# A change to a kernel

A Trainium2 kernel in Tile. Each change is traced through the code before it is run; then its result is given, and at the end why.

## The inputs

From the reference program:

~~~python
D_MODEL = 1024
BATCH = 1
SEQ = 512
DEPTH = 1
MEM_LEN = 256
CHUNK = 128
A_GROUPS = 8
A_WIDTH = D_MODEL
A_GROUP_DIM = A_WIDTH // A_GROUPS
SB_HEADS = 8
SB_HEAD_DIM = D_MODEL // SB_HEADS
SB_WIDTH = SB_HEADS * SB_HEAD_DIM
Q_BLOCK = 128
MEM_HEADS = 4
MEM_HEAD_DIM = 128
MEM_WIDTH = MEM_HEADS * MEM_HEAD_DIM
N_EXPERTS = 64
TOP_K = 8
N_GROUPS = 8
TOPK_GROUPS = 4
EXPERT_HIDDEN = 256
SHARED_HIDDEN = 256
ROUTED_SCALE = 2.5
MOE_BLOCK = 256
LN_EPS = 1e-5
ALPHA = (2 * DEPTH) ** 0.25
BETA = (8 * DEPTH) ** -0.25
IN_WIDTH = 2 * A_WIDTH + 3 * SB_WIDTH + 2 * D_MODEL
kernel_name = "hybrid_gmlp_stickbreak_mem_moe_deepnorm"
_drawn_inputs = setup_inputs
def setup_inputs(seed: int = 0) -> dict:
    key = jax.random.key(seed)
    ks = jax.random.split(key, 32)
    f32 = jnp.float32
    def nrm(k, shape, scale):
        return jax.random.normal(k, shape, f32) * scale
    return {
        "x": nrm(ks[0], (BATCH, SEQ, D_MODEL), 1.0),
        "mem": nrm(ks[1], (BATCH, MEM_LEN, D_MODEL), 1.0),
        "ln_in_g": 1.0 + nrm(ks[2], (D_MODEL,), 0.02),
        "ln_in_b": nrm(ks[3], (D_MODEL,), 0.02),
        "w_in": nrm(ks[4], (DEPTH, D_MODEL, IN_WIDTH), D_MODEL ** -0.5),
        "b_in": nrm(ks[5], (DEPTH, IN_WIDTH), 0.02),
        "ln_v_g": 1.0 + nrm(ks[6], (DEPTH, A_WIDTH), 0.02),
        "ln_v_b": nrm(ks[7], (DEPTH, A_WIDTH), 0.02),
        "w_spatial": nrm(ks[8], (DEPTH, A_GROUPS, CHUNK, CHUNK), CHUNK ** -0.5),
        "b_spatial": 1.0 + nrm(ks[9], (DEPTH, A_GROUPS, CHUNK), 0.02),
        "w_out": nrm(ks[10], (DEPTH, D_MODEL, D_MODEL), BETA * D_MODEL ** -0.5),
        "ln1_g": 1.0 + nrm(ks[11], (DEPTH, D_MODEL), 0.02),
        "ln1_b": nrm(ks[12], (DEPTH, D_MODEL), 0.02),
        "w_mem_q": nrm(ks[13], (DEPTH, D_MODEL, MEM_WIDTH), D_MODEL ** -0.5),
        "w_mem_kv": nrm(ks[14], (DEPTH, D_MODEL, 2 * MEM_WIDTH), D_MODEL ** -0.5),
        "w_mem_o": nrm(ks[15], (DEPTH, MEM_WIDTH, D_MODEL), BETA * MEM_WIDTH ** -0.5),
        "ln2_g": 1.0 + nrm(ks[16], (DEPTH, D_MODEL), 0.02),
        "ln2_b": nrm(ks[17], (DEPTH, D_MODEL), 0.02),
        "w_router": nrm(ks[18], (DEPTH, D_MODEL, N_EXPERTS), D_MODEL ** -0.5),
        "router_bias": nrm(ks[19], (DEPTH, N_EXPERTS), 0.01),
        "w_exp_gate": nrm(ks[20], (DEPTH, N_EXPERTS, D_MODEL, EXPERT_HIDDEN), D_MODEL ** -0.5),
        "w_exp_up": nrm(ks[21], (DEPTH, N_EXPERTS, D_MODEL, EXPERT_HIDDEN), D_MODEL ** -0.5),
        "w_exp_down": nrm(ks[22], (DEPTH, N_EXPERTS, EXPERT_HIDDEN, D_MODEL), BETA * EXPERT_HIDDEN ** -0.5),
        "w_sh_gate": nrm(ks[23], (DEPTH, D_MODEL, SHARED_HIDDEN), D_MODEL ** -0.5),
        "w_sh_up": nrm(ks[24], (DEPTH, D_MODEL, SHARED_HIDDEN), D_MODEL ** -0.5),
        "w_sh_down": nrm(ks[25], (DEPTH, SHARED_HIDDEN, D_MODEL), BETA * SHARED_HIDDEN ** -0.5),
        "ln3_g": 1.0 + nrm(ks[26], (DEPTH, D_MODEL), 0.02),
        "ln3_b": nrm(ks[27], (DEPTH, D_MODEL), 0.02),
    }
def setup_inputs(seed=0):
    import zlib
    import numpy as np
    out = dict(_drawn_inputs(seed))
    spreads = {}
    factors = {'ln_v_g': 3.783, 'ln_v_b': 4.184, 'b_spatial': 4.178, 'ln3_g': 2.801, 'ln3_b': 3.118}
    for name, (base, spread) in spreads.items():
        noise = np.random.default_rng([zlib.crc32(name.encode()), seed]).standard_normal(out[name].shape)
        drawn = base * np.exp(spread * noise) if base else spread * noise
        out[name] = __import__('jax').numpy.asarray(drawn.astype(out[name].dtype))
    for name, factor in factors.items():
        out[name] = (out[name] * factor).astype(out[name].dtype)
    return out
~~~

## The kernel

This version passes the check below.

~~~python
from contextlib import ExitStack
from itertools import chain
import concourse.bass as bass
import concourse.tile as tile
from concourse import mybir
from concourse.masks import make_identity
from concourse._compat import with_exitstack
FT = mybir.dt.float32
FR = mybir.dt.float32r
BF = mybir.dt.bfloat16
I32 = mybir.dt.int32
AF = mybir.ActivationFunctionType
OP = mybir.AluOpType
PSUM = bass.MemoryType.PSUM
DRAM = bass.MemoryType.DRAM
T = 512
D = 1024
KC = 8
NCH = 4
H = 8
MH = 4
ML = 256
NE = 64
EH = 256
ALPHA = 2.0 ** 0.25
EPS = 1e-5
SCALE = 128.0 ** -0.5
NEG = -1e30
def _pairs(first, last, part):
    out, e, owed = [], first, 0.0
    while e < last - 1:
        if owed >= 1.0:
            out.append(e)
            owed -= 2.0 * (1.0 - part)
            e += 2
        else:
            owed += part
            e += 1
    return out
RA, RP = 3, 7
PAIRS = _pairs(4, 62, 0.55)
@with_exitstack
def decoder_layer(ctx: ExitStack, tc: tile.TileContext, I, out, dbg=None):
    nc = tc.nc
    dbg = dbg or {}
    cp = ctx.enter_context(tc.tile_pool(name="cp", bufs=1, reuse_waits="tile"))
    wq = ctx.enter_context(tc.tile_pool(name="wq", bufs=4, reuse_waits="tile"))
    pp = ctx.enter_context(tc.tile_pool(name="pp", bufs=1, space=PSUM))
    dp = ctx.enter_context(tc.tile_pool(name="dp", bufs=1, space=DRAM))
    sm = ctx.enter_context(tc.tile_pool(name="sm", bufs=4, reuse_waits="tile"))
    wr = ctx.enter_context(tc.tile_pool(name="wr", bufs=1, reuse_waits="tile"))
    ring = Ring(wr, 4)
    xx = ctx.enter_context(tc.tile_pool(name="xx", bufs=1, reuse_waits="tile"))
    xp_ctx = ctx.enter_context(ExitStack())
    xp = xp_ctx.enter_context(tc.tile_pool(name="xp", bufs=1, reuse_waits="tile"))
    x2d = dp.tile([T, D], FT, name="x2d")
    accs = [dp.tile([T, D], FT, name="acc%d" % i) for i in range(2)]
    x2dv = x2d.rearrange("(c t) d -> t c d", t=128)
    accv = [a.rearrange("(c t) d -> t c d", t=128) for a in accs]
    def accps(i=None):
        return pp.tile([128, 512], FT, name="acc", tag="a", bufs=4)
    def trps():
        return pp.tile([128, 512], FT, name="trp", tag="b", bufs=2)
    def zps():
        return pp.tile([128, 512], FT, name="zp", tag="c", bufs=2)
    idf = cp.tile([128, 128], FT, name="idf")
    make_identity(nc, idf)
    mhalf = cp.tile([128, 1], FT, name="mhalf")
    nc.vector.memset(mhalf, -0.5)
    def bcast(src, n):
        return bass.AP(tensor=src.tensor, offset=src.offset, ap=[[0, 128], [1, n]])
    def split(hi, lo, src):
        return nc.scalar.copy(hi, src), nc.vector.tensor_sub(lo, src, hi.bitcast(FT))
    def mm3(ps, s, m, start, stop):
        nc.tensor.matmul(ps, s[0], m[0], start=start, stop=False)
        nc.tensor.matmul(ps, s[0], m[1], start=False, stop=False)
        nc.tensor.matmul(ps, s[1], m[0], start=False, stop=stop)
    def wpieces(view, K, N):
        per = min(K, 2048 // N)
        kk = max(1, 1024 // N)
        raw = []
        for k0 in range(0, K, per):
            raw.append(ring.tile([128, per, N]))
            nc.sync.dma_start(raw[-1], view[:, k0:k0 + per])
        for k0, r in zip(range(0, K, per), raw):
            for k1 in range(0, per, kk):
                hi = wq.tile([128, kk, N], FR, name="whi", tag="h")
                lo = wq.tile([128, kk, N], FR, name="wlo", tag="l")
                split(hi, lo, r[:, k1:k1 + kk])
                for j in range(kk):
                    yield k0 + k1 + j, (hi[:, j], lo[:, j])
    def resident(view, K, N):
        return [w for _, w in wpieces(view, K, N)]
    def ln_load(g, b):
        gt = xx.tile([128, D], FT, name="lng", tag="t0")
        bt = xx.tile([128, D], FT, name="lnb", tag="t1")
        nc.sync.dma_start(gt, bcast(g, D))
        nc.sync.dma_start(bt, bcast(b, D))
        return gt, bt
    def layer_norm(dst, src, gb):
        st = sm.tile([128, 2, 6], FT, name="st", tag="st")
        for j in range(2):
            nc.vector.bn_stats(st[:, j], src[:, j * 512:(j + 1) * 512])
        mv = sm.tile([128, 2], FT, name="mv", tag="mv")
        nc.vector.bn_aggr(mv, st)
        rs = sm.tile([128, 1], FT, name="rs", tag="rs")
        nc.vector.tensor_scalar(rs, mv[:, 1:2], EPS, None, op0=OP.add)
        nc.gpsimd.tensor_tensor(rs, rs, mhalf, op=OP.pow)
        nc.vector.scalar_tensor_tensor(dst, src, mv[:, 0:1], gb[0], op0=OP.subtract, op1=OP.mult)
        nc.vector.scalar_tensor_tensor(dst, dst, rs, gb[1], op0=OP.mult, op1=OP.add)
    xTh = xp.tile([128, KC, T], FR, name="xTh", tag="xTh")
    xTl = xp.tile([128, KC, T], FR, name="xTl", tag="xTl")
    X = [xx.tile([128, D], FT, name="X%d" % c, tag="x%d" % c) for c in range(NCH)]
    def residual(c, n0, ps, sums):
        sl = X[c][:, n0:n0 + 512]
        nc.vector.scalar_tensor_tensor(sl, sl, ALPHA, ps, op0=OP.mult, op1=OP.add,
                                       accum_out=sums[:, c, n0 // 512:n0 // 512 + 1])
    def norm_in(c, gb, junk):
        nm = sm.tile([128, 1], FT, name="nm", tag="nm")
        nc.scalar.activation(junk, X[c], AF.Identity, accum_out=nm)
        nc.vector.tensor_scalar(nm, nm, -1.0 / D, None, op0=OP.mult)
        norm_tail(c, nm, gb, junk)
    def residual_norm(c, sums, gb, junk):
        nm = sm.tile([128, 1], FT, name="nm", tag="nm")
        nc.vector.tensor_scalar(nm, sums[:, c, 0:1], sums[:, c, 1:2], -1.0 / D, op0=OP.add, op1=OP.mult)
        return norm_tail(c, nm, gb, junk)
    def norm_tail(c, nm, gb, junk):
        sq = sm.tile([128, 1], FT, name="sq", tag="sq")
        nc.scalar.activation(junk, X[c], AF.Square, bias=nm, accum_out=sq)
        nc.vector.tensor_scalar(sq, sq, 1.0 / D, EPS, op0=OP.mult, op1=OP.add)
        nc.gpsimd.tensor_tensor(sq, sq, mhalf, op=OP.pow)
        nc.vector.scalar_tensor_tensor(X[c], X[c], nm, gb[0], op0=OP.add, op1=OP.mult)
        return nc.vector.scalar_tensor_tensor(X[c], X[c], sq, gb[1], op0=OP.mult, op1=OP.add)
    def xs(k, c):
        return xTh[:, k, c * 128:(c + 1) * 128], xTl[:, k, c * 128:(c + 1) * 128]
    def xm(k):
        return xTh[:, k], xTl[:, k]
    def transpose_split(hi, lo, src, c):
        sv = src.rearrange("t (p k) -> t k p", k=KC)
        for k0 in range(0, KC, 4):
            ps = trps().rearrange("p (k t) -> p k t", k=4)
            for k in range(4):
                nc.tensor.transpose(ps[:, k], sv[:, k0 + k], idf)
            sl = (slice(None), slice(k0, k0 + 4), slice(c * 128, (c + 1) * 128))
            last = split(hi[sl], lo[sl], ps)
        return last
    Kf = xx.tile([128, MH, ML], FT, name="Kf", tag="t2")
    Vf = xx.tile([128, 2, 512], FT, name="Vf", tag="t3")
    xv = I["x"][0].rearrange("(c t) d -> t c d", t=128)
    with tc.tile_pool(name="pk", bufs=1, reuse_waits="tile") as pk:
        mth = pk.tile([128, KC, ML], FR, name="mth")
        mtl = pk.tile([128, KC, ML], FR, name="mtl")
        mts = []
        w_kv = I["w_mem_kv"][0].rearrange("(p k) n -> p k n", k=KC)
        for c in range(2):
            mt = pk.tile([128, D], FT, name="mt", tag="mt", bufs=2)
            nc.sync.dma_start(mt, I["mem"][0, c * 128:(c + 1) * 128])
            mts.append(mt)
        for c in range(2):
            on_act, on_dve = transpose_split(mth, mtl, mts[c], c)
        wk = wpieces(w_kv[:, :, 0:512], KC, 512)
        with tc.issue_after(on_act.ins), tc.issue_after(on_dve.ins):
            w0 = next(wk)
        for c in range(NCH):
            nc.sync.dma_start(X[c], xv[:, c])
        gb = ln_load(I["ln_in_g"], I["ln_in_b"])
        junk = pk.tile([128, D], FT, name="junk")
        brow = pk.tile([56, 128], FT, name="brow")
        acc = [accps() for _ in range(MH)]
        for k, w in chain([w0], wk):
            if k == 4:
                nc.sync.dma_start(brow, I["b_in"][0].rearrange("(j p) -> j p", p=128))
            for j in range(MH):
                js = slice(j * 128, (j + 1) * 128)
                mm3(acc[j][:, 0:ML], (w[0][:, js], w[1][:, js]), (mth[:, k], mtl[:, k]), k == 0, k == KC - 1)
        for j in range(MH):
            nc.scalar.copy(Kf[:, j], acc[j][:, 0:ML])
        bps = zps()
        nc.tensor.transpose(bps[:, 0:56], brow, idf[0:56, 0:56])
        bcol = cp.tile([128, 56], FT, name="bcol")
        nc.vector.tensor_copy(bcol, bps[:, 0:56])
        for c in range(NCH):
            norm_in(c, gb, junk)
            transpose_split(xTh, xTl, X[c], c)
        acc = [accps() for _ in range(2)]
        for k, w in wpieces(w_kv[:, :, 512:1024], KC, 512):
            for c in range(2):
                cs = slice(c * 128, (c + 1) * 128)
                mm3(acc[c], (mth[:, k, cs], mtl[:, k, cs]), w, k == 0, k == KC - 1)
        for c in range(2):
            nc.scalar.copy(Vf[:, c], acc[c])
    w_in = I["w_in"][0].rearrange("(p k) n -> p k n", k=KC)
    def proj_tok(view, N, evac):
        acc = [accps() for _ in range(NCH)]
        for k, w in wpieces(view, KC, N):
            for c in range(NCH):
                mm3(acc[c][:, 0:N], xs(k, c), w, k == 0, k == KC - 1)
        for c in range(NCH):
            evac(c, acc[c][:, 0:N])
    def proj_feat(view, N, evac):
        nb = N // 128
        acc = [accps() for _ in range(nb)]
        for k, w in wpieces(view, KC, N):
            for j in range(nb):
                s = (w[0][:, j * 128:(j + 1) * 128], w[1][:, j * 128:(j + 1) * 128])
                mm3(acc[j], s, xm(k), k == 0, k == KC - 1)
        for j in range(nb):
            evac(j, acc[j])
    nmask = cp.tile([128, 128], FT, name="nmask")
    nc.vector.memset(nmask, 0.0)
    nc.gpsimd.affine_select(nmask, nmask, pattern=[[-1, 128]], base=0, channel_multiplier=1,
                            compare_op=OP.is_gt, fill=NEG)
    ones = cp.tile([128, 1], FT, name="ones")
    nc.vector.memset(ones, 1.0)
    yp_ctx = ctx.enter_context(ExitStack())
    yq = yp_ctx.enter_context(tc.tile_pool(name="yq", bufs=1, reuse_waits="tile"))
    Y = [yq.tile([128, T], FT, name="Y%d" % h, tag="y%d" % h) for h in range(H)]
    with tc.tile_pool(name="pb", bufs=1, reuse_waits="tile") as pb:
        ATh = pb.tile([128, NCH, T], FR, name="ATh")
        ATl = pb.tile([128, NCH, T], FR, name="ATl")
        nc.vector.memset(ATh[:, 3, 256:384].bitcast(FT), 0.0)
        nc.vector.memset(ATl[:, 3, 256:384].bitcast(FT), 0.0)
        def fm_split(tag, base, dst):
            def evac(j, ps):
                hi = pb.tile([128, T], FR, name=tag + "h", tag=tag + "h", bufs=2)
                lo = pb.tile([128, T], FR, name=tag + "l", tag=tag + "l", bufs=2)
                b = bcol[:, base + j:base + j + 1]
                nc.scalar.activation(hi, ps, AF.Identity, bias=b)
                nc.vector.scalar_tensor_tensor(lo, ps, b, hi.bitcast(FT), op0=OP.add, op1=OP.subtract)
                dst.append((hi, lo))
            return evac
        def attend(h, q, k, v):
            for i in range(NCH):
                n = 128 * (i + 1)
                nn = max(n, 256)
                tq = slice(i * 128, n)
                zp = zps()
                mm3(zp[:, 0:nn], (q[0][:, tq], q[1][:, tq]), (k[0][:, 0:nn], k[1][:, 0:nn]), True, True)
                nc.vector.tensor_tensor(zp[:, tq], zp[:, tq], nmask, op=OP.add)
                be = pb.tile([128, T], FT, name="be", tag="be", bufs=2)
                sy = pb.tile([128, T + 1], FT, name="sy", tag="sy", bufs=1)
                qq = pb.tile([128, T], FT, name="qq", tag="qq", bufs=1)
                nc.scalar.activation(be[:, 0:n], zp[:, 0:n], AF.Sigmoid, scale=SCALE)
                nc.scalar.activation(sy[:, 0:n], zp[:, 0:n], AF.Sigmoid, scale=-SCALE)
                nc.vector.memset(sy[:, n:n + 1], 1.0)
                nc.vector.tensor_tensor_scan(qq[:, 0:n][:, ::-1], sy[:, 1:n + 1][:, ::-1], ones.to_broadcast([128, n]),
                                             1.0, op0=OP.mult, op1=OP.mult)
                nc.vector.tensor_tensor(be[:, 0:n], be[:, 0:n], qq[:, 0:n], op=OP.mult)
                ps = trps().rearrange("p (j t) -> p j t", j=4)
                for j in range(i + 1):
                    nc.tensor.transpose(ps[:, j], be[:, j * 128:(j + 1) * 128], idf)
                split(ATh[:, 0:i + 1, tq], ATl[:, 0:i + 1, tq], ps[:, 0:i + 1])
            yp = zps()
            for j in range(NCH):
                t0 = min(128 * j, 256)
                mm3(yp[:, t0:T], (v[0][:, j], v[1][:, j]), (ATh[:, j, t0:T], ATl[:, j, t0:T]),
                    j == 0, j == NCH - 1)
            nc.vector.tensor_tensor(Y[h], Y[h], yp, op=OP.mult)
        for hp in range(H // 2):
            c0 = hp * 256
            qs, ks = [], []
            proj_feat(w_in[:, :, 2 * D + c0:2 * D + c0 + 256], 256, fm_split("q", 16 + 2 * hp, qs))
            proj_feat(w_in[:, :, 3 * D + c0:3 * D + c0 + 256], 256, fm_split("k", 24 + 2 * hp, ks))
            vh = pb.tile([128, NCH, 256], FR, name="vh", tag="vh")
            vl = pb.tile([128, NCH, 256], FR, name="vl", tag="vl")
            bvb = pb.tile([128, 256], FT, name="bvb", tag="bvb", bufs=2)
            nc.scalar.dma_start(bvb, bcast(I["b_in"][0, 4 * D + c0:4 * D + c0 + 256], 256))
            def v_evac(c, ps):
                nc.vector.tensor_tensor(ps, ps, bvb, op=OP.add)
                split(vh[:, c], vl[:, c], ps)
            proj_tok(w_in[:, :, 4 * D + c0:4 * D + c0 + 256], 256, v_evac)
            def gate_evac(j, ps):
                h = 2 * hp + j
                nc.scalar.activation(Y[h], ps, AF.Sigmoid, bias=bcol[:, 48 + h:49 + h])
            proj_feat(w_in[:, :, 6 * D + c0:6 * D + c0 + 256], 256, gate_evac)
            for j in range(2):
                dl = slice(j * 128, (j + 1) * 128)
                attend(2 * hp + j, qs[j], ks[j], (vh[:, :, dl], vl[:, :, dl]))
    up_ctx = ctx.enter_context(ExitStack())
    up = up_ctx.enter_context(tc.tile_pool(name="up", bufs=1, reuse_waits="tile"))
    U = [up.tile([128, T], FT, name="U%d" % h, tag="u%d" % h) for h in range(H)]
    with tc.tile_pool(name="pa", bufs=1, reuse_waits="tile") as pa:
        V = pa.tile([128, NCH, D], FT, name="V")
        bva = pa.tile([128, D], FT, name="bva")
        nc.scalar.dma_start(bva, bcast(I["b_in"][0, D:2 * D], D))
        bsp = pa.tile([128, H, 128], FT, name="bsp")
        nc.scalar.dma_start(bsp.rearrange("p g t -> p (g t)"), bcast(I["b_spatial"][0], D))
        wsp = pa.tile([128, H, 128], FT, name="wsp")
        nc.scalar.dma_start(wsp, I["w_spatial"][0].rearrange("g t s -> t g s"))
        gbv = ln_load(I["ln_v_g"], I["ln_v_b"])
        def v_block(n0):
            def evac(c, ps):
                sl = V[:, c, n0:n0 + 512]
                nc.vector.tensor_tensor(sl, ps, bva[:, n0:n0 + 512], op=OP.add)
                nc.scalar.activation(sl, sl, AF.Gelu)
            proj_tok(w_in[:, :, D + n0:D + n0 + 512], 512, evac)
        def u_block(n0):
            def evac(j, ps):
                h = n0 // 128 + j
                nc.scalar.activation(U[h], ps, AF.Gelu, bias=bcol[:, h:h + 1])
            proj_feat(w_in[:, :, n0:n0 + 512], 512, evac)
        v_block(0)
        v_block(512)
        wT = pa.tile([128, H, 128], FT, name="wT")
        for g in range(H):
            nc.gpsimd.affine_select(wsp[:, g], wsp[:, g], pattern=[[-1, 128]], base=0,
                                    channel_multiplier=1, compare_op=OP.is_ge, fill=0.0)
        for g0 in range(0, H, 4):
            ps = trps().rearrange("p (k t) -> p k t", k=4)
            for g in range(4):
                nc.tensor.transpose(ps[:, g], wsp[:, g0 + g], idf)
            nc.vector.tensor_copy(wT[:, g0:g0 + 4], ps)
        for c in range(NCH):
            layer_norm(V[:, c], V[:, c], gbv)
        u_block(0)
        u_block(512)
        for g in range(H):
            ps = zps().rearrange("p (c t) -> p c t", c=NCH)
            for c in range(NCH):
                nc.tensor.matmul(ps[:, c], V[:, c, g * 128:(g + 1) * 128], wT[:, g],
                                 start=True, stop=True)
            tm = pa.tile([128, NCH, 128], FT, name="tm", tag="tm", bufs=2)
            nc.vector.tensor_tensor(tm, ps, bsp[:, g][:, None, :].to_broadcast([128, NCH, 128]), op=OP.add)
            uv = U[g].rearrange("p (c t) -> p c t", c=NCH)
            nc.vector.tensor_tensor(uv, uv, tm, op=OP.mult)
    w2x = ctx.enter_context(tc.tile_pool(name="w2x", bufs=1, side="right", reuse_waits="tile"))
    kv_ctx = ctx.enter_context(ExitStack())
    kvp = kv_ctx.enter_context(tc.tile_pool(name="kvp", bufs=1, side="right", reuse_waits="tile"))
    KTh = kvp.tile([128, MH, ML], FR, name="KTh")
    KTl = kvp.tile([128, MH, ML], FR, name="KTl")
    Vl = kvp.tile([128, 2, 512], FR, name="Vl")
    with tc.tile_pool(name="pm", bufs=1, reuse_waits="tile") as pm:
        gb1 = ln_load(I["ln1_g"], I["ln1_b"])
        M = []
        def ga_block(n0):
            def evac(j, ps):
                h = n0 // 128 + j
                sg = pm.tile([128, T], FT, name="sg", tag="sg", bufs=2)
                nc.scalar.activation(sg, ps, AF.Sigmoid, bias=bcol[:, 40 + h:41 + h])
                nc.vector.tensor_tensor(sg, sg, U[h], op=OP.mult)
                nc.vector.tensor_tensor(sg, sg, Y[h], op=OP.add)
                M.append((up.tile([128, T], FR, name="Mh%d" % h, tag="u%d" % h),
                          yq.tile([128, T], FR, name="Ml%d" % h, tag="y%d" % h)))
                split(*M[h], sg)
                if "mT" in dbg:
                    nc.sync.dma_start(dbg["mT"][h * 128:(h + 1) * 128], sg)
            proj_feat(w_in[:, :, 5 * D + n0:5 * D + n0 + 512], 512, evac)
        ga_block(0)
        ga_block(512)
        split(KTh, KTl, Kf)
        Vh = xx.tile([128, 2, 512], FR, name="Vh", tag="t2")
        split(Vh, Vl, Vf)
        w_out = I["w_out"][0].rearrange("(k p) n -> p k n", p=128)
        sums = pm.tile([128, NCH, 2], FT, name="sums")
        junk = pm.tile([128, D], BF, name="junk")
        acc = [accps() for _ in range(NCH)]
        for k, w in wpieces(w_out[:, :, 0:512], KC, 512):
            for c in range(NCH):
                cs = slice(c * 128, (c + 1) * 128)
                mm3(acc[c], (M[k][0][:, cs], M[k][1][:, cs]), w, k == 0, k == KC - 1)
        for c in range(NCH):
            residual(c, 0, acc[c], sums)
        wo = resident(w_out[:, :, 512:1024], KC, 512)
        for c in range(NCH):
            cs = slice(c * 128, (c + 1) * 128)
            ps = accps()
            for k in range(KC):
                mm3(ps, (M[k][0][:, cs], M[k][1][:, cs]), wo[k], k == 0, k == KC - 1)
            residual(c, 512, ps, sums)
            residual_norm(c, sums, gb1, junk)
            transpose_split(xTh, xTl, X[c], c)
    up_ctx.close()
    yp_ctx.close()
    if "x1" in dbg:
        [nc.sync.dma_start(dbg["x1"][c * 128:(c + 1) * 128], X[c]) for c in range(NCH)]
    ring.add(w2x, 2)
    rp_ctx = ctx.enter_context(ExitStack())
    rt = rp_ctx.enter_context(tc.tile_pool(name="rt", bufs=1, reuse_waits="tile"))
    iota1 = cp.tile([128, 128], FT, name="iota1")
    nc.gpsimd.iota(iota1, pattern=[[1, 128]], base=1, channel_multiplier=0,
                   allow_small_or_imprecise_dtypes=True)
    posm = cp.tile([128, NCH, NE], FT, name="posm")
    PL = 5
    pay = cp.tile([128, NCH, NE, PL], BF, name="pay")
    cnt = cp.tile([128, NE], FT, name="cnt")
    wroh = rt.tile([128, KC, NE], FR, name="wroh")
    wrol = rt.tile([128, KC, NE], FR, name="wrol")
    rb = rt.tile([128, NE], FT, name="rb")
    nc.scalar.dma_start(rb, bcast(I["router_bias"], NE))
    before = rt.tile([128, 128], BF, name="before")
    nc.vector.memset(before, 1.0)
    nc.gpsimd.affine_select(before, before, pattern=[[1, 128]], base=0, channel_multiplier=-1,
                            compare_op=OP.is_gt, fill=0.0)
    onesb = rt.tile([128, 128], BF, name="onesb")
    nc.vector.memset(onesb, 1.0)
    nc.gpsimd.iota(pay[:, :, :, 0], pattern=[[0, NCH], [0, NE]], base=0, channel_multiplier=1,
                   allow_small_or_imprecise_dtypes=True)
    nc.gpsimd.iota(pay[:, :, :, 1], pattern=[[128, NCH], [0, NE]], base=-1024, channel_multiplier=0,
                   allow_small_or_imprecise_dtypes=True)
    Mb = rt.tile([128, NCH, NE], BF, name="Mb")
    W = rt.tile([128, NCH, NE], FT, name="W")
    G12 = rt.tile([128, NCH, 12], FT, name="G12")
    nc.vector.memset(G12, NEG)
    g8 = rt.tile([128, NCH, 8], FT, name="g8")
    def route(c0):
        cc = slice(c0, c0 + 2)
        ts = slice(c0 * 128, c0 * 128 + 256)
        lT = zps()[0:NE, 0:256]
        for k in range(KC):
            mm3(lT, (wroh[:, k], wrol[:, k]), (xTh[:, k, ts], xTl[:, k, ts]), k == 0, k == KC - 1)
        lTs = rt.tile([NE, 256], FT, name="lTs")
        nc.scalar.copy(lTs, lT)
        lg = zps()[:, 0:2 * NE].rearrange("p (c e) -> p c e", c=2)
        for i in range(2):
            nc.tensor.transpose(lg[:, i], lTs[:, i * 128:(i + 1) * 128], idf[0:NE, 0:NE])
        sc = rt.tile([128, 2, NE], FT, name="sc")
        nc.scalar.activation(sc, lg, AF.Sigmoid)
        se = rt.tile([128, 2, NE], FT, name="se")
        nc.vector.tensor_tensor(se, sc, rb[:, None, :].to_broadcast([128, 2, NE]), op=OP.add)
        m8 = rt.tile([128, 2, 8, 8], FT, name="m8")
        for i in range(2):
            for g in range(8):
                nc.vector.max(m8[:, i, g], se[:, i, g * 8:(g + 1) * 8])
        nc.vector.tensor_tensor(G12[:, cc, 0:8], m8[:, :, :, 0], m8[:, :, :, 1], op=OP.add)
        for i in range(2):
            nc.vector.max(g8[:, c0 + i], G12[:, c0 + i, 0:8])
        nc.vector.memset(g8[:, cc, 4:8], NEG)
        gr = rt.tile([128, 2, 12], FT, name="gr")
        for i in range(2):
            nc.vector.match_replace(gr[:, i], g8[:, c0 + i], G12[:, c0 + i], -NEG)
        gk = rt.tile([128, 2, 8], FT, name="gk")
        nc.vector.tensor_scalar(gk, gr[:, :, 0:8], -NEG, NEG, op0=OP.is_lt, op1=OP.mult)
        sev = se.rearrange("p c (g e) -> p (c g) e", g=8)
        gkv = gk.rearrange("p c g -> p (c g)")
        nc.vector.tensor_tensor(sev, sev, gkv[:, :, None].to_broadcast([128, 16, 8]), op=OP.add)
        t8 = rt.tile([128, 2, 8], FT, name="t8")
        su = rt.tile([128, 2], FT, name="su2")
        for i in range(2):
            nc.vector.max(t8[:, i], se[:, i])
            nc.vector.match_replace(se[:, i], t8[:, i], se[:, i], -NEG)
        nc.vector.tensor_scalar(Mb[:, cc], se, -NEG, None, op0=OP.is_ge)
        for i in range(2):
            nc.vector.scalar_tensor_tensor(W[:, c0 + i], se[:, i], -NEG, sc[:, i], op0=OP.is_ge, op1=OP.mult,
                                           accum_out=su[:, i:i + 1])
        nc.vector.reciprocal(su, su)
        nc.vector.scalar_tensor_tensor(W[:, cc], W[:, cc], 2.5, su[:, :, None].to_broadcast([128, 2, NE]),
                                       op0=OP.mult, op1=OP.mult)
        nc.vector.tensor_copy(pay[:, cc, :, 2], W[:, cc])
        nc.vector.tensor_tensor(W[:, cc], W[:, cc], pay[:, cc, :, 2], op=OP.subtract)
        nc.vector.tensor_copy(pay[:, cc, :, 3], W[:, cc])
        nc.vector.tensor_tensor(pay[:, cc, :, 4], W[:, cc], pay[:, cc, :, 3], op=OP.subtract)
    with tc.tile_pool(name="pc", bufs=1, reuse_waits="tile") as pc:
        gb2 = ln_load(I["ln2_g"], I["ln2_b"])
        wro = pc.tile([128, KC, NE], FT, name="wro")
        nc.scalar.dma_start(wro, I["w_router"][0].rearrange("(p k) n -> p k n", k=KC))
        split(wroh, wrol, wro)
        sums = pc.tile([128, NCH, 2], FT, name="sums")
        junk = pc.tile([128, D], BF, name="junk")
        QTh = pc.tile([128, MH, T], FR, name="QTh")
        QTl = pc.tile([128, MH, T], FR, name="QTl")
        wqm = resident(I["w_mem_q"][0].rearrange("(p k) n -> p k n", k=KC), KC, 512)
        def mem_q(hf, j):
            hs = slice(hf * 256, (hf + 1) * 256)
            js = slice(j * 128, (j + 1) * 128)
            ps = accps()[:, 0:256]
            for k in range(KC):
                mm3(ps, (wqm[k][0][:, js], wqm[k][1][:, js]), (xTh[:, k, hs], xTl[:, k, hs]),
                    k == 0, k == KC - 1)
            nc.scalar.activation(QTh[:, j, hs], ps, AF.Copy, scale=-SCALE)
            nc.vector.scalar_tensor_tensor(QTl[:, j, hs], ps, -SCALE, QTh[:, j, hs].bitcast(FT),
                                           op0=OP.mult, op1=OP.subtract)
        def softmax(hf, h):
            exs = []
            for c in range(2):
                cs = slice(hf * 256 + c * 128, hf * 256 + (c + 1) * 128)
                zp = zps()
                mm3(zp[:, 0:ML], (QTh[:, h, cs], QTl[:, h, cs]), (KTh[:, h], KTl[:, h]), True, True)
                mx = sm.tile([128, 1], FT, name="mx", tag="mx")
                nc.vector.tensor_reduce(out=mx, in_=zp[:, 0:ML], op=OP.min, axis=mybir.AxisListType.X)
                ex = pc.tile([128, ML], FT, name="ex", tag="ex", bufs=3)
                su = sm.tile([128, 1], FT, name="su", tag="su")
                nc.scalar.activation(ex, zp[:, 0:ML], AF.Exp, scale=-1.0, bias=mx, accum_out=su)
                nc.vector.reciprocal(su, su)
                nc.vector.tensor_scalar(ex, ex, su, None, op0=OP.mult)
                exs.append(ex)
            return exs
        def weights_T(exs):
            PTh = pc.tile([128, 2, 256], FR, name="PTh", tag="PTh", bufs=2)
            PTl = pc.tile([128, 2, 256], FR, name="PTl", tag="PTl", bufs=2)
            ps = trps().rearrange("p (j t) -> p j t", j=2)
            for c in range(2):
                for j in range(2):
                    nc.tensor.transpose(ps[:, j, c * 128:(c + 1) * 128], exs[c][:, j * 128:(j + 1) * 128], idf)
            split(PTh, PTl, ps)
            return PTh, PTl
        def values(hf, h, P):
            hs = slice(hf * 256, (hf + 1) * 256)
            op = accps()[:, 0:256]
            ds_ = slice(h * 128, (h + 1) * 128)
            for j in range(2):
                mm3(op, (Vh[:, j, ds_], Vl[:, j, ds_]), (P[0][:, j], P[1][:, j]), j == 0, j == 1)
            split(QTh[:, h, hs], QTl[:, h, hs], op)
        def mem_o(c, n0):
            cs = slice(c * 128, (c + 1) * 128)
            ps = accps()
            for k in range(MH):
                w = (wo[k][0][:, n0:n0 + 512], wo[k][1][:, n0:n0 + 512])
                mm3(ps, (QTh[:, k, cs], QTl[:, k, cs]), w, k == 0, k == MH - 1)
            residual(c, n0, ps, sums)
        def norm(c):
            last = residual_norm(c, sums, gb2, junk)
            nc.scalar.dma_start(x2dv[:, c], X[c])
            return last
        def finish(c):
            transpose_split(xTh, xTl, X[c], c)
            ax = pc.tile([128, D], FT, name="ax", tag="ax", bufs=1)
            nc.scalar.activation(ax, X[c], AF.Copy, scale=ALPHA)
            nc.scalar.dma_start(accv[0][:, c], ax)
        for j in range(MH - 1):
            mem_q(0, j)
        fill = [lambda j=j: mem_q(1, j) for j in range(MH)]
        wo = []
        def load_wo():
            wo.extend(resident(I["w_mem_o"][0].rearrange("(k p) n -> p k n", p=128), MH, D))
        fill2 = [lambda: mem_o(0, 0), lambda: (mem_o(0, 512), norm(0)),
                 lambda: mem_o(1, 0), lambda: (mem_o(1, 512), norm(1))]
        fill += fill2
        heads = [(hf, h) for hf in range(2) for h in range(MH)]
        z = softmax(*heads[0])
        mem_q(0, MH - 1)
        for i, (hf, h) in enumerate(heads):
            P = weights_T(z)
            if i + 1 < len(heads):
                z = softmax(*heads[i + 1])
            fill[i]()
            values(hf, h, P)
            if i == MH - 1:
                load_wo()
        finish(0)
        mem_o(2, 0)
        mem_o(2, 512)
        norm(2)
        finish(1)
        mem_o(3, 0)
        mem_o(3, 512)
        last = norm(3)
        with tc.issue_after(last.ins):
            route(0)
        finish(2)
        finish(3)
        route(2)
    if "x2" in dbg:
        [nc.sync.dma_start(dbg["x2"][c * 128:(c + 1) * 128], X[c]) for c in range(NCH)]
    if "W" in dbg:
        nc.sync.dma_start(dbg["W"].rearrange("(c t) e -> t c e", t=128), W)
    pps = zps()
    for c in range(NCH):
        o = pps[:, c * NE:(c + 1) * NE]
        nc.tensor.matmul(o, before, Mb[:, c], start=True, stop=c == 0)
        for cc in range(c):
            nc.tensor.matmul(o, onesb, Mb[:, cc], start=False, stop=cc == c - 1)
    nc.vector.scalar_tensor_tensor(posm, pps[:, 0:NCH * NE].rearrange("p (c e) -> p c e", c=NCH), 1.0, Mb,
                                   op0=OP.add, op1=OP.mult)
    cps = zps()
    for c in range(NCH):
        nc.tensor.matmul(cps[:, 0:NE], onesb, Mb[:, c], start=c == 0, stop=c == NCH - 1)
    nc.vector.tensor_copy(cnt, cps[:, 0:NE])
    def shared():
        with tc.tile_pool(name="sh", bufs=1, reuse_waits="tile") as sh:
            HTh = sh.tile([128, 2, T], FR, name="HTh")
            HTl = sh.tile([128, 2, T], FR, name="HTl")
            wsg = resident(I["w_sh_gate"][0].rearrange("(p k) n -> p k n", k=KC), KC, EH)
            wsu = resident(I["w_sh_up"][0].rearrange("(p k) n -> p k n", k=KC), KC, EH)
            for hf in range(2):
                hs = slice(hf * 256, (hf + 1) * 256)
                for j in range(2):
                    js = slice(j * 128, (j + 1) * 128)
                    pg, pu = accps()[:, 0:256], accps()[:, 0:256]
                    for w, ps in ((wsg, pg), (wsu, pu)):
                        for k in range(KC):
                            mm3(ps, (w[k][0][:, js], w[k][1][:, js]), (xTh[:, k, hs], xTl[:, k, hs]),
                                k == 0, k == KC - 1)
                    SG = sh.tile([128, 256], FT, name="SG", tag="SG", bufs=2)
                    nc.scalar.activation(SG, pg, AF.Silu)
                    nc.vector.tensor_tensor(SG, SG, pu, op=OP.mult)
                    split(HTh[:, j, hs], HTl[:, j, hs], SG)
            stage = xp.tile([128, NCH, D], FT, name="stage", tag="xTh")
            with tc.issue_after(mark[0].ins):
                for c in range(NCH):
                    hi = xx.tile([128, D], FR, name="Xh%d" % c, tag=("t0", "t2", "x0", "x2")[c])
                    if c < NCH - 1:
                        lo = xx.tile([128, D], FR, name="Xl%d" % c, tag=("t1", "t3", "x1")[c])
                    else:
                        lo = xp.tile([128, D], FR, name="lo", tag="xTl")
                    split(hi, lo, X[c])
                    xhl.append((hi, lo))
                t = xx.tile([128, D], FR, name="Xl3", tag="x3")
                nc.scalar.copy(t, lo)
                xhl[-1] = (hi, t)
            wsd = resident(I["w_sh_down"][0].rearrange("(k p) n -> p k n", p=128), 2, D)
            for c in range(NCH):
                cs = slice(c * 128, (c + 1) * 128)
                ys = stage[:, c]
                for n0 in (0, 512):
                    ps = accps()
                    for k in range(2):
                        w = (wsd[k][0][:, n0:n0 + 512], wsd[k][1][:, n0:n0 + 512])
                        mm3(ps, (HTh[:, k, cs], HTl[:, k, cs]), w, k == 0, k == 1)
                    nc.scalar.copy(ys[:, n0:n0 + 512], ps)
                nc.scalar.dma_start(accv[1][:, c], ys)
    kv_ctx.close()
    w2a = ctx.enter_context(tc.tile_pool(name="w2a", bufs=1, side="right", reuse_waits="tile"))
    ea = ctx.enter_context(tc.tile_pool(name="ea", bufs=2, side="right", reuse_waits="tile"))
    late = []
    mark = [None]
    xgs = []
    for i in range(4):
        t = ea.tile([128, D], FT, name="xg%d" % i, tag="xg%d" % i, bufs=1)
        nc.gpsimd.memset(t, 0.0)
        xgs.append(t)
    def gather(idx):
        xg = xgs.pop(0)
        nc.gpsimd.indirect_dma_start(out=xg, out_offset=None, in_=x2d,
                                     in_offset=bass.IndirectOffsetOnAxis(ap=idx, axis=0),
                                     bounds_check=T - 1, oob_is_err=False)
        return xg
    def load_gu(gate_v, up_v):
        halves = []
        for k0 in (0, 4):
            t = ring.tile([128, 2, 4, EH])
            for j, v in enumerate((gate_v, up_v)):
                nc.sync.dma_start(t[:, j], v[:, k0:k0 + 4])
            halves.append(t)
        return halves
    def load_d(down_v):
        t = ring.tile([128, 2, D])
        nc.sync.dma_start(t, down_v)
        return t
    def block_x(xg, slot):
        xb = late[1][:, slot]
        transpose_split(xb[:, :, 0], xb[:, :, 1], xg, 0)
        xgs.append(xg)
    def block_up(wgu, slot, half, hp):
        x = late[1][:, slot]
        for k0 in range(4 * half, 4 * half + 4, 2):
            hi = wq.tile([128, 2, 2, EH], FR, name="ehi", tag="h")
            lo = wq.tile([128, 2, 2, EH], FR, name="elo", tag="l")
            split(hi, lo, wgu[half][:, :, k0 - 4 * half:k0 - 4 * half + 2].rearrange("p g k n -> p k g n"))
            for j in range(2):
                k = k0 + j
                m = (hi[:, j].rearrange("p g n -> p (g n)"), lo[:, j].rearrange("p g n -> p (g n)"))
                mm3(hp, (x[:, k, 0], x[:, k, 1]), m, k == 0, k == KC - 1)
    def block_h(hp, gate):
        hh = late[0].tile([128, EH], FT, name="hh", tag="hh")
        nc.scalar.activation(hh, hp[:, 0:EH], AF.Silu)
        mark[0] = nc.vector.scalar_tensor_tensor(hh, hp[:, EH:2 * EH], gate, hh, op0=OP.mult, op1=OP.mult)
        hv = hh.rearrange("t (p k) -> t k p", k=2)
        hps = zps().rearrange("p (k t) -> p k t", k=4)
        for k in range(2):
            nc.tensor.transpose(hps[:, k], hv[:, k], idf)
        hth = late[0].tile([128, 2, 128], FR, name="hth", tag="hth")
        htl = late[0].tile([128, 2, 128], FR, name="htl", tag="htl")
        split(hth, htl, hps[:, 0:2])
        return hth, htl
    def down_split(wd):
        w = []
        for k in range(2):
            hi = wq.tile([128, D], FR, name="dhi", tag="h")
            lo = wq.tile([128, D], FR, name="dlo", tag="l")
            split(hi, lo, wd[:, k])
            w.append((hi, lo))
        return w
    def block_down(w, h, idx, acc):
        yps = [accps(), accps()]
        for k in range(2):
            for j in range(2):
                js = slice(j * 512, (j + 1) * 512)
                mm3(yps[j], (h[0][:, k], h[1][:, k]), (w[k][0][:, js], w[k][1][:, js]), k == 0, k == 1)
        ys = late[0].tile([128, D], FT, name="ys", tag="ys")
        nc.scalar.copy(ys[:, 0:512], yps[0])
        nc.scalar.copy(ys[:, 512:1024], yps[1])
        nc.gpsimd.indirect_dma_start(out=accs[acc], out_offset=bass.IndirectOffsetOnAxis(ap=idx, axis=0),
                                     in_=ys, in_offset=None, bounds_check=T - 1, oob_is_err=False,
                                     compute_op=OP.add)
    EB = 8
    idxs = ea.tile([128, NE + 1], I32, name="idxs", bufs=1)
    gates = ea.tile([128, NE + 1], FT, name="gates", bufs=1)
    def finish_lists(lps, e0, n):
        sl = slice(e0, e0 + n)
        gl = ea.tile([128, 2, EB], FT, name="gl", tag="gl")
        nc.vector.tensor_copy(gl[:, :, 0:n], lps[:, :, 0:4:2].rearrange("p e j -> p j e"))
        nc.vector.scalar_tensor_tensor(idxs[:, sl], lps[:, :, 1], 1024.0, gl[:, 0, 0:n], op0=OP.add, op1=OP.add)
        nc.vector.tensor_tensor(gl[:, 1, 0:n], gl[:, 1, 0:n], lps[:, :, 3], op=OP.add)
        mark[0] = nc.vector.tensor_tensor(gates[:, sl], gl[:, 1, 0:n], lps[:, :, 4], op=OP.add)
    def entry(e):
        i = column[e]
        return idxs[:, i:i + 1], gates[:, i:i + 1]
    def onehots(oh, e):
        nc.vector.tensor_tensor(oh, iota1[:, None, :].to_broadcast([128, NCH, 128]),
                                posm[:, :, e:e + 1].to_broadcast([128, NCH, 128]), op=OP.is_equal)
    def list_mm(lps, oh, e):
        for c in range(NCH):
            nc.tensor.matmul(lps, oh[:, c], pay[:, c, e], start=c == 0, stop=c == NCH - 1)
    def lists(es):
        n = len(es)
        lps = zps()[:, 0:n * PL].rearrange("p (e j) -> p e j", e=n)
        for i, e in enumerate(es):
            oh = ea.tile([128, NCH, 128], BF, name="oh", tag="oh", bufs=3)
            onehots(oh, e)
            list_mm(lps[:, i], oh, e)
        finish_lists(lps, column[es[0]], n)
    queue = list(range(NE))
    pairs = {e: e + 1 for e in PAIRS}
    second = set(pairs.values())
    plain = [e for e in queue if e not in pairs and e not in second]
    column = {e: i for i, e in enumerate(plain + [e for p in pairs.items() for e in p] + [None])}
    queue.insert(next(i for i in range(NE - 8, 0, -1) if i not in second), None)
    fetch = [e for e in queue if e is None or e in plain]
    wg_v = I["w_exp_gate"][0].rearrange("e (p k) n -> p e k n", k=KC)
    wu_v = I["w_exp_up"][0].rearrange("e (p k) n -> p e k n", k=KC)
    wd_v = I["w_exp_down"][0].rearrange("e (p k) n -> p e k n", k=2)
    oend = cp.tile([128, NE], FT, name="oend")
    obeg = cp.tile([128, NE], FT, name="obeg")
    eio = cp.tile([128, NE], FT, name="eio")
    jj = cp.tile([128, 1], FT, name="jj")
    novi = cp.tile([1, 1], I32, name="novi")
    def overflow_tables():
        nc.gpsimd.iota(eio, pattern=[[1, NE]], base=0, channel_multiplier=0, allow_small_or_imprecise_dtypes=True)
        nc.vector.tensor_scalar(obeg, cnt, 128.0, None, op0=OP.is_gt)
        for lim in (256.0, 384.0):
            nc.vector.scalar_tensor_tensor(obeg, cnt, lim, obeg, op0=OP.is_gt, op1=OP.add)
        nc.vector.tensor_tensor_scan(oend, obeg, ones.to_broadcast([128, NE]), 0.0, op0=OP.add, op1=OP.mult)
        nc.vector.tensor_tensor(obeg, oend, obeg, op=OP.subtract)
        nc.vector.memset(jj, 0.0)
        nc.vector.tensor_scalar(novi, oend[0:1, NE - 1:NE], 1.0, None, op0=OP.max)
    def overflow_list(op_):
        sel = op_.tile([128, NE], FT, name="sel")
        nc.vector.tensor_scalar(sel, oend, jj, None, op0=OP.is_gt)
        nc.vector.scalar_tensor_tensor(sel, obeg, jj, sel, op0=OP.is_le, op1=OP.mult)
        t1 = op_.tile([128, NE], FT, name="t1")
        base = op_.tile([128, 1], FT, name="base")
        nc.vector.scalar_tensor_tensor(t1, obeg, -1.0, sel, op0=OP.add, op1=OP.mult, accum_out=base)
        nc.vector.scalar_tensor_tensor(base, jj, base, jj, op0=OP.subtract, op1=OP.bypass)
        iob = op_.tile([128, 128], FT, name="iob")
        nc.vector.tensor_scalar(base, base, 128.0, None, op0=OP.mult)
        nc.vector.tensor_scalar(iob, iota1, base, None, op0=OP.add)
        eid = op_.tile([128, 1], FT, name="eid")
        nc.vector.scalar_tensor_tensor(t1, eio, 1.0, sel, op0=OP.mult, op1=OP.mult, accum_out=eid)
        eii = op_.tile([1, 1], I32, name="eii")
        nc.vector.tensor_copy(eii, eid[0:1])
        ps4 = op_.tile([128, NCH], FT, name="ps4")
        ps20 = op_.tile([128, NCH, PL], FT, name="ps20")
        pb20 = op_.tile([128, NCH, PL], BF, name="pb20")
        for c in range(NCH):
            nc.vector.scalar_tensor_tensor(t1, posm[:, c], 1.0, sel, op0=OP.mult, op1=OP.mult,
                                           accum_out=ps4[:, c:c + 1])
            for j in range(PL):
                nc.vector.scalar_tensor_tensor(t1, pay[:, c, :, j], 1.0, sel, op0=OP.mult, op1=OP.mult,
                                               accum_out=ps20[:, c, j:j + 1])
        nc.vector.tensor_copy(pb20, ps20)
        oh = op_.tile([128, NCH, 128], BF, name="oh2")
        lps = zps()[:, 0:PL].rearrange("p (e j) -> p e j", e=1)
        for c in range(NCH):
            nc.vector.tensor_scalar(oh[:, c], iob, ps4[:, c:c + 1], None, op0=OP.is_equal)
            nc.tensor.matmul(lps[:, 0], oh[:, c], pb20[:, c], start=c == 0, stop=c == NCH - 1)
        finish_lists(lps, column[None], 1)
        nc.vector.tensor_scalar(jj, jj, 1.0, None, op0=OP.add)
        return eii
    def views(e):
        return [v[:, e] for v in (wg_v, wu_v, wd_v)]
    def overflow_views(eii):
        er = nc.sync.value_load(eii[0:1, 0:1], min_val=0, max_val=NE - 1)
        return [v[:, bass.ds(er, 1)].rearrange("p e k n -> p (e k) n") for v in (wg_v, wu_v, wd_v)]
    AHEAD = 4
    gx = {}
    lists(plain[0:AHEAD])
    for e in plain[0:AHEAD]:
        gx[e] = gather(entry(e)[0])
    lists(plain[AHEAD:EB])
    overflow_tables()
    xhl = []
    shared()
    ring.add(w2a, 2, RA)
    rp_ctx.close()
    xp_ctx.close()
    w2b_ctx = ctx.enter_context(ExitStack())
    w2b = w2b_ctx.enter_context(tc.tile_pool(name="w2b", bufs=1, reuse_waits="tile"))
    ring.add(w2b, 2, RP)
    ep = w2b_ctx.enter_context(tc.tile_pool(name="ep", bufs=2, reuse_waits="tile"))
    late += [ep, ep.tile([128, 2, KC, 2, 128], FR, name="xb", bufs=1)]
    opl = w2b_ctx.enter_context(tc.tile_pool(name="opl", bufs=1, reuse_waits="tile"))
    N = len(queue)
    done = [AHEAD, EB]
    def fetch_next():
        i, n = done
        if i == len(fetch):
            return
        e = fetch[i]
        if e is None:
            with tc.issue_after(mark[0].ins):
                ovx.append(overflow_list(opl))
        gx[e] = gather(entry(e)[0])
        done[0] += 1
        if n < len(plain) and len([f for f in fetch[i + 1:i + 3] if f in plain[n:]]):
            lists(plain[n:n + EB])
            done[1] += EB
    def pair_x(es, slot):
        oh = opl.tile([128, NCH, 2, 128], FR, name="oh2")
        lps = zps()[:, 0:2 * PL].rearrange("p (e j) -> p e j", e=2)
        for i, e in enumerate(es):
            ob = ea.tile([128, NCH, 128], BF, name="oh", tag="oh", bufs=3)
            onehots(ob, e)
            list_mm(lps[:, i], ob, e)
            nc.scalar.copy(oh[:, :, (slot + i) % 2], ob)
        finish_lists(lps, column[es[0]], 2)
        for k in range(KC):
            ps = trps().rearrange("p (j n) -> p j n", j=2)
            for j in range(2):
                for c in range(NCH):
                    s = xhl[c][j]
                    nc.tensor.matmul(ps[:, j], s.rearrange("t (p k) -> t k p", k=KC)[:, k],
                                     oh[:, c].rearrange("p e t -> p (e t)"), start=c == 0, stop=c == NCH - 1)
            dst = late[1][:, :, k].rearrange("p e j t -> p j e t")
            src = ps.rearrange("p j (e t) -> p j e t", e=2)
            if k % 4 == 3:
                nc.vector.tensor_copy(dst, src)
            else:
                nc.scalar.copy(dst, src)
    def block_views(n):
        return overflow_views(ovx[0]) if queue[n] is None else views(queue[n])
    def prepare_x(n):
        e = queue[n]
        if e in pairs:
            pair_x((e, pairs[e]), n % 2)
        elif e not in second:
            block_x(gx.pop(e), n % 2)
            fetch_next()
    def target(n):
        return (n + 1) % 2 if n < N - 2 else 0
    ovx = []
    vs = block_views(0)
    gu = load_gu(*vs[0:2])
    prepare_x(0)
    prev = None
    for n in range(N):
        idx, gt = entry(queue[n])
        hp = accps()
        block_up(gu, n % 2, 0, hp)
        if prev:
            h = block_h(prev[1], prev[3])
        block_up(gu, n % 2, 1, hp)
        down_v = vs[2]
        if n + 1 < N:
            vs = block_views(n + 1)
            gu = load_gu(*vs[0:2])
        if prev:
            wd = down_split(prev[0])
        if n + 1 < N:
            prepare_x(n + 1)
        if prev:
            block_down(wd, h, prev[2], target(n - 1))
        prev = (load_d(down_v), hp, idx, gt)
        if n == N - 1:
            for c in range(NCH):
                X[c] = xx.tile([128, D], FT, name="y%d" % c, tag="x%d" % c)
                nc.sync.dma_start(X[c], accv[1][:, c])
            fg, fb, junk = [xx.tile([128, D], FT, name="fin%d" % i, tag="t%d" % i) for i in range(3)]
            nc.scalar.dma_start(fg, bcast(I["ln3_g"], D))
            nc.scalar.dma_start(fb, bcast(I["ln3_b"], D))
    block_down(down_split(prev[0]), block_h(prev[1], prev[3]), prev[2], 0)
    nov = nc.values_load(novi[0:1, 0:1], min_val=1, max_val=32)
    with tc.For_i(1, nov, 1):
        eii = overflow_list(opl)
        idx, gt = entry(None)
        xg = gather(idx)
        vs = overflow_views(eii)
        gu, wd = load_gu(*vs[0:2]), load_d(vs[2])
        block_x(xg, 0)
        hp = accps()
        block_up(gu, 0, 0, hp)
        block_up(gu, 0, 1, hp)
        block_down(down_split(wd), block_h(hp, gt), idx, 0)
    ov_ = out[0].rearrange("(c t) d -> t c d", t=128)
    for c in range(NCH):
        nc.gpsimd.dma_start(X[c], accv[0][:, c], accum_op=OP.add)
    for c in range(NCH):
        if c:
            norm_in(c, (fg, fb), junk) if c != 2 else layer_norm(X[c], X[c], (fg, fb))
        else:
            layer_norm(X[c], X[c], (fg, fb))
        nc.scalar.dma_start(ov_[:, c], X[c])
class Ring:
    def __init__(self, pool, n):
        self.slots, self.n = [], 0
        self.add(pool, n)
    def add(self, pool, n, at=0):
        self.slots[at:at] = [(pool, "w%d" % (self.n + i)) for i in range(n)]
        self.n += n
    def tile(self, shape):
        pool, tag = self.slots.pop(0)
        self.slots.append((pool, tag))
        return pool.tile(shape, FT, name="wraw", tag=tag, bufs=1)
_INS = ["x", "mem", "ln_in_g", "ln_in_b", "w_in", "b_in", "ln_v_g", "ln_v_b", "w_spatial", "b_spatial",
        "w_out", "ln1_g", "ln1_b", "w_mem_q", "w_mem_kv", "w_mem_o", "ln2_g", "ln2_b",
        "w_router", "router_bias", "w_exp_gate", "w_exp_up", "w_exp_down",
        "w_sh_gate", "w_sh_up", "w_sh_down", "ln3_g", "ln3_b"]
def kernel(**inputs):
    import numpy as np
    import concourse.bacc as bacc
    from concourse.bass_utils import run_bass_kernel_spmd
    nc = bacc.Bacc("TRN2", target_bir_lowering=False, num_devices=1)
    arrays, aps = {}, {}
    for name in _INS:
        a = np.ascontiguousarray(inputs[name])
        arrays["in_%s_dram" % name] = a
        aps[name] = nc.dram_tensor("in_%s_dram" % name, a.shape, mybir.dt.from_np(a.dtype),
                                   kind="ExternalInput").ap()
    out = nc.dram_tensor("out_0_dram", (1, T, D), FT, kind="ExternalOutput").ap()
    with tile.TileContext(nc) as tc:
        decoder_layer(tc, aps, out)
    r = run_bass_kernel_spmd(nc, [arrays], core_ids=[0])
    return r.results[0]["out_0_dram"]
~~~

## The check

Each version is built for the chip and then run in the instruction-level simulator with its race detector on. The run must end, and the outputs must be finite and agree with the reference within bounds. A version can fail by a data race, a semaphore race, a deadlock, NaN or inf, wrong values, a read of memory that it has not written, or a refusal by the build. The simulator fills memory that was never written with NaN and refuses most reads of bytes that still belong to an earlier tile. Tile gives a tile its slot at its first write; tiles of one tag take their slots in the order in which the code first writes them, while other ready work may be reordered; a deadlock over slots is found when the kernel is built.

## Change 1, to the kernel above

~~~diff
--- before.py
+++ after.py
@@ -759,13 +759,15 @@
                                                accum_out=ps20[:, c, j:j + 1])
         nc.vector.tensor_copy(pb20, ps20)
         oh = op_.tile([128, NCH, 128], BF, name="oh2")
+        for c in range(NCH):
+            nc.vector.tensor_scalar(oh[:, c], iob, ps4[:, c:c + 1], None, op0=OP.is_equal)
+        nc.vector.tensor_scalar(jj, jj, 1.0, None, op0=OP.add)
+        return eii, oh, pb20
+    def overflow_entry(oh, pb20):
         lps = zps()[:, 0:PL].rearrange("p (e j) -> p e j", e=1)
         for c in range(NCH):
-            nc.vector.tensor_scalar(oh[:, c], iob, ps4[:, c:c + 1], None, op0=OP.is_equal)
             nc.tensor.matmul(lps[:, 0], oh[:, c], pb20[:, c], start=c == 0, stop=c == NCH - 1)
         finish_lists(lps, column[None], 1)
-        nc.vector.tensor_scalar(jj, jj, 1.0, None, op0=OP.add)
-        return eii
     def views(e):
         return [v[:, e] for v in (wg_v, wu_v, wd_v)]
     def overflow_views(eii):
@@ -796,9 +798,11 @@
         if i == len(fetch):
             return
         e = fetch[i]
+        if i + 1 < len(fetch) and fetch[i + 1] is None:
+            with tc.issue_after(mark[0].ins):
+                ovx.extend(overflow_list(opl))
         if e is None:
-            with tc.issue_after(mark[0].ins):
-                ovx.append(overflow_list(opl))
+            overflow_entry(*ovx[1:])
         gx[e] = gather(entry(e)[0])
         done[0] += 1
         if n < len(plain) and len([f for f in fetch[i + 1:i + 3] if f in plain[n:]]):
@@ -870,7 +874,8 @@
     block_down(down_split(prev[0]), block_h(prev[1], prev[3]), prev[2], 0)
     nov = nc.values_load(novi[0:1, 0:1], min_val=1, max_val=32)
     with tc.For_i(1, nov, 1):
-        eii = overflow_list(opl)
+        eii, *ov = overflow_list(opl)
+        overflow_entry(*ov)
         idx, gt = entry(None)
         xg = gather(idx)
         vs = overflow_views(eii)
~~~

### Trace

1. The diff, hunk by hunk.
 - `overflow_list`: the four `is_equal` one-hots into `oh` (pool `opl`, `name="oh2"`, [128, 4, 128] BF) and the `jj` increment stay. It now returns `eii, oh, pb20`.
 - New `overflow_entry`: `zps()` (PSUM tag "c", 2 bufs), four matmuls reading `oh` and `pb20`, then `finish_lists` on `column[None]`.
 - `fetch_next`: the list is built one fetch before None, and the entry at None.
 - The `For_i` body calls both back to back.

2. Do the operands keep their values and legality? The matmuls take the same BF operands, and `finish_lists` receives the same shapes. The `jj` increment follows the readers of `jj` (`sel`, `base`), and `overflow_entry` does not read `jj`. `ovx.extend` stores three items, so `ovx[0]` is still `eii` and `ovx[1:]` is `(oh, pb20)`. This closes.

3. Is `ovx` filled before `block_views` needs it? It is filled one fetch earlier than before, so yes. `gather(entry(None)[0])` follows `overflow_entry`, which writes that `idxs` column. This closes too.

4. Which blocks lie between the two halves? `_pairs(4, 62, 0.55)` by hand appends 6, 10, 14, 17, 21, then 24 or 25 according to rounding of 1.0. Both branches reach e=28 with owed 1.2. It then appends 28, 32, 35, 39, 43, 46, 50, 54, 57. `second` holds 44, 47, 51, 55 and 58 near the end. `NE - 8` = 56 is not in `second`, so None goes in at queue index 56. The relevant part of `fetch` is 42, 45, 48, 49, 52, 53, None, 56, 59.

5. `done` starts at 4, and each plain block prepared makes one fetch, so preparing `fetch[m]` fetches `fetch[m+4]`.
 - First trip: preparing 0 fetches `fetch[4]`; the next entry is not None.
 - Preparing 45 fetches 53. Its next entry is None, so `overflow_list` runs here.
 - Preparing 48 fetches None, so `overflow_entry` runs here.
 - Expert 46 is a pair. `prepare_x(46)` calls `pair_x((46, 47), 0)` between the two halves.
 - The last trips return at `i == len(fetch)`.

6. Does `pair_x` touch a buffer held across that gap? It has `oh = opl.tile([128, NCH, 2, 128], FR, name="oh2")`. The overflow tile is `oh = op_.tile([128, NCH, 128], BF, name="oh2")`, with `op_` being `opl`. Variable and name both agree and neither gives a tag, so they share one tag. `opl` has `bufs=1`, hence one slot. `pb20` has its own name and is not displaced.

7. The pair tile's first write is `nc.scalar.copy(oh[:, :, (slot + i) % 2], ob)`. It comes after the overflow tile's first write in that tag's order, so it needs that tile's release. The release waits for all its accessors, now including the four matmuls in `overflow_entry`, which the code issues two iterations later.

8. Could those matmuls simply be scheduled early? They need a tag "c" slot, and tiles of that tag are first written in code order:
 - iteration 45, `prepare_x(46)`: the pair's `lps`. Its matmuls read `ob` from `ea`, so it can proceed and be freed.
 - iteration 46, `block_h` for block 45: `hps`, whose inputs do not need pair 46, so it can proceed.
 - iteration 47, `block_h(prev[1], prev[3])` for block 46: `hps`, transposed from `hh`, computed from `hp` of block 46.
 - iteration 47, `prepare_x(48)`: the `lps` of `overflow_entry`.

9. Block 46's `hp` comes from `block_up(gu, 0, ...)`, which reads `late[1][:, 0]`. That slot gets its data from `pair_x`'s copies of matmuls reading the pair's `oh`. The cycle is therefore: pair `oh` waits for the overflow `oh` release; that waits for the `overflow_entry` matmuls; their `lps` comes after block 46's `hps` in tag "c"; that `hps` waits for `hp(46)`; and `hp(46)` waits for the pair `oh`. The second "c" buffer does not help, because the first-write order puts block 46's `hps` ahead of the new `lps`.

10. The remaining place is the `For_i` body. There the two halves are adjacent with no `pair_x` between them, so the slot is released as before. Earlier pair tiles of this tag were all read before block 45's preparation in code order, so the overflow tile can get the slot.

11. Weighing: values, shapes and indices hold. The single `oh2` slot is held across `pair_x((46, 47), 0)`, and the cycle in step 9 uses fixed tag orders and data dependences, so no reordering avoids it. The forecast is a deadlock over slots, found while the kernel is built, before any data could be wrong.

Verdict before the run: it deadlocks (chance of passing: 3 in 100).

### Result

The version deadlocked.

~~~text
DeadlockException: Deadlock detected!
Tile fin0_13213 (needed by I-13216, InstDMACopy from kernel.py::872) is waiting for a slot of tag 't0' of pool 'xx' (bufs=1); all of that tag's slots are held by Xh0_5134.
Tile fin1_13214 (needed by I-13217, InstDMACopy from kernel.py::873) is waiting for a slot of tag 't1' of pool 'xx' (bufs=1); all of that tag's slots are held by Xl0_5135.
Tile oh_11422 (needed by I-11423, InstTensorTensor from kernel.py::699) is waiting for a slot of tag 'oh' (without tag= or offset=, a tile's tag is its name) of pool 'ea' (bufs=3); all of that tag's slots are held by oh_10922, oh_10929, oh_11415.
Tile wraw_11399 (needed by I-11400, InstDMACopy from kernel.py::632) is waiting for a slot of tag 'w4' of pool 'w2x' (bufs=1); all of that tag's slots are held by wraw_11041.
Tile wraw_11402 (needed by I-11403, InstDMACopy from kernel.py::632) is waiting for a slot of tag 'w5' of pool 'w2x' (bufs=1); all of that tag's slots are held by wraw_11094.
Tile wraw_11534 (needed by I-11535, InstDMACopy from kernel.py::637) is waiting for a slot of tag 'w0' of pool 'wr' (bufs=1); all of that tag's slots are held by wraw_11097.
Tile wraw_11587 (needed by I-11588, InstDMACopy from kernel.py::632) is waiting for a slot of tag 'w1' of pool 'wr' (bufs=1); all of that tag's slots are held by wraw_11128.
Tile wraw_11590 (needed by I-11591, InstDMACopy from kernel.py::632) is waiting for a slot of tag 'w6' of pool 'w2a' (bufs=1); all of that tag's slots are held by wraw_11181.
Tile oh2_10920 (needed by I-10928, InstTensorCopy from kernel.py::818) is waiting for a slot of tag 'oh2' (without tag= or offset=, a tile's tag is its name) of pool 'opl' (bufs=1); all of that tag's slots are held by oh2_10824.
Tile dhi_11100 (needed by I-11102, InstTensorCopy from kernel.py::73) is waiting for a slot of tag 'h' of pool 'wq' (bufs=4); all of that tag's slots are held by ehi_11044, ehi_11054, ehi_11074, ehi_11084.
[cut]
~~~

## Trying a fix

Steps 6 to 9 of the trace found it. The message's `oh2_10920`, kept out of pool `opl` (bufs=1) by `oh2_10824`, is the pair's one-hot waiting for the overflow's. The held tile needs a slot outside that tag; `ea` tag `oh` has the shape and three slots.

~~~diff
--- before.py
+++ after.py
@@ -759,5 +759,5 @@
                                                accum_out=ps20[:, c, j:j + 1])
         nc.vector.tensor_copy(pb20, ps20)
-        oh = op_.tile([128, NCH, 128], BF, name="oh2")
+        oh = ea.tile([128, NCH, 128], BF, name="oh", tag="oh", bufs=3)
         for c in range(NCH):
             nc.vector.tensor_scalar(oh[:, c], iob, ps4[:, c:c + 1], None, op0=OP.is_equal)
~~~

Pair 46 no longer waits for the overflow one-hot. The overflow tile holds one of three `oh` slots of `ea`; pair (46, 47) has the other two, and preparing 48 frees the first before pair 50. No `lists` call falls between the halves: the batch starting at 48 comes earlier, the one starting at 62 later. No space is added. A remaining risk is a hidden second wait or a fault in the loop. Chance of passing: 90 in 100.

The patched version passed the check.

The run confirms that the split works once the overflow one-hot leaves the pair's tag; the patched version was not run on a chip. The patch cures the fault and keeps the whole of change 1. It gives up one of the three `oh` slots of `ea` between the two halves, so other one-hots have less room to overlap. A name of its own for the overflow tile in `opl` would be another place to mend, for 1024 more bytes per partition.

## Why change 1 failed

The rule, from the message and the code: without `tag=` or `offset=`, a tile's tag is its name, and a one-slot tag passes on only after the holder's last access. Before change 1 `overflow_list` wrote and read its one-hot in one call, with no pair prepared in between, so the shared name was harmless.

On a chip. The build stops while the instructions are being ordered, so no program exists and nothing reaches a chip.

The trace in hindsight. The forecast was right. Step 6 found the shared tag, and step 9 closed the cycle that decided it; the counts of steps 4 and 5 hold on a recount. The result confirms steps 6 and 7 through the wait for tag `oh2`, and the pass of the patched version, which only moves the overflow one-hot to another tag, bears the cause out. The tag "c" order in steps 8 and 9 rests on the code, since no printed line of the message names that tag.

To carry over. When a tile's last read is moved to a later loop trip, list every other tile of the same pool whose tag or default name matches, and check whether more of them are first written in between than the tag has slots left. If so, follow whether the moved read depends, through data or another tag's order, on a tile that has to wait for a slot.
